# A change to a kernel

A Trainium2 kernel in raw Bass. Each change is traced through the code before it is run; then its result is given, and at the end why.

## The inputs

From the reference program:

~~~python
D_MODEL = 1024
BATCH = 1
SEQ = 512
DEPTH = 1
ATTN_HEADS = 8
HEAD_DIM = 64
ATTN_WIDTH = ATTN_HEADS * HEAD_DIM
CONV_WIDTH = D_MODEL - ATTN_WIDTH
CONV_KERNEL = 31
D_FF = 2816
FFN_KERNEL = 3
BLOCK_Q = 128
IN_WIDTH = 3 * ATTN_WIDTH + 2 * CONV_WIDTH
EPS = 1e-6
MIX_WIDTH = D_MODEL
HG_HEADS = 4
HG_DK = 128
HG_DV = 128
HG_KEY_WIDTH = HG_HEADS * HG_DK
HG_VAL_WIDTH = HG_HEADS * HG_DV
HG_CHUNK = 64
ATT_HEADS = 8
ATT_KV_HEADS = 2
ATT_GROUP = ATT_HEADS // ATT_KV_HEADS
ATT_HD = 64
ATT_Q_WIDTH = ATT_HEADS * ATT_HD
ATT_KV_WIDTH = ATT_KV_HEADS * ATT_HD
WINDOW = 128
ATT_BLOCK = 128
HG_COLS = 2 * HG_KEY_WIDTH + 2 * HG_VAL_WIDTH
ATT_COLS = ATT_Q_WIDTH + 2 * ATT_KV_WIDTH
IN_COLS = HG_COLS + ATT_COLS
CONV_W = 3
_drawn_inputs = setup_inputs
def setup_inputs(seed=0):
    out = dict(first_inputs(seed))
    for name, value in second_inputs(seed + 1).items():
        if name != "x":
            out[name + "_2"] = value
    return out
def setup_inputs(seed=0):
    import zlib
    import numpy as np
    out = dict(_drawn_inputs(seed))
    spreads = {}
    factors = {'norm1_g': 3.983,
     'q_norm_g': 8.0,
     'k_norm_g': 8.0,
     'conv_dw_b': 4.268,
     'conv_ln_g': 5.813,
     'conv_ln_b': 8.0,
     'norm2_g': 4.181,
     'ffn_dw_b': 8.0,
     'norm_mix_w_2': 3.323,
     'b_attn_2': 47.008,
     'hg_norm_w_2': 18.988,
     'sinks_2': 64.0,
     'norm_ffn_w_2': 12.406,
     'conv_b_2': 17.893,
     'final_norm_w_2': 22.957}
    for name, (base, spread) in spreads.items():
        noise = np.random.default_rng([zlib.crc32(name.encode()), seed]).standard_normal(out[name].shape)
        drawn = base * np.exp(spread * noise) if base else spread * noise
        out[name] = __import__('jax').numpy.asarray(drawn.astype(out[name].dtype))
    for name, factor in factors.items():
        out[name] = (out[name] * factor).astype(out[name].dtype)
    return out
~~~

## The kernel

This version passes the check below. Parts that the changes do not touch are left out, as marked.

~~~python
from contextlib import ExitStack
import concourse.bass as bass
from concourse import mybir
ALU = mybir.AluOpType
ACT = mybir.ActivationFunctionType
F32 = mybir.dt.float32
F32R = mybir.dt.float32r
I32 = mybir.dt.int32
AX = mybir.AxisListType
P = 128
SEQ = 512
TT = SEQ // P
DM = 1024
KD = DM // P
DFF = 2816
KF = DFF // P
NUP = KF // 2
# ... lines 18 to 23 left out
U_IN2, U_OUT2, U_UP2, U_DOWN2, U_END = 94, 116, 124, 168, 190
C_N1, C_N2, C_NM, C_NF = 0, 8, 16, 24
C_CB, C_LG, C_LB, C_LL, C_HG = 32, 36, 40, 44, 52
# ... lines 27 to 46 left out
):
    with ExitStack() as ctx:
        def sb(name, shape, dt=F32, stack=ctx):
            return stack.enter_context(nc.sbuf_tensor(name, shape, dt))
        def sem(name):
            return ctx.enter_context(nc.semaphore(name))
        xT = sb("xT", [P, KD, SEQ])
        h_hi = sb("h_hi", [P, KD, SEQ], F32R)
        h_lo = sb("h_lo", [P, KD, SEQ], F32R)
# ... lines 56 to 60 left out
        par = sb("par", [P, 4, P])
# ... lines 62 to 67 left out
        rbs = sb("rbs", [P, SEQ])
# ... lines 69 to 90 left out
        with ExitStack() as mid:
            m_hi = sb("m_hi", [P, 4, SEQ], F32R, stack=mid)
            m_lo = sb("m_lo", [P, 4, SEQ], F32R, stack=mid)
            kT = sb("kT", [P, 2, SEQ], stack=mid)
            vT = sb("vT", [P, SEQ], stack=mid)
            vt2 = sb("vt2", [P, TT, P], stack=mid)
            aq = sb("aq", [P, 4, SEQ], stack=mid)
            kk = sb("kk", [P, 4, SEQ], stack=mid)
            qq = sb("qq", [P, 4, SEQ], stack=mid)
            bb = sb("bb", [P, 4, SEQ], stack=mid)
            vh = sb("vh", [P, TT, SEQ], stack=mid)
            lmask = sb("lmask", [P, 7, P], I32, stack=mid)
            cmask = sb("cmask", [P, SEQ], stack=mid)
            band = sb("band", [P, 2 * P], stack=mid)
            lbt = sb("lbt", [P, 8, 4], stack=mid)
            with ExitStack() as sliding:
                sm = sb("sm", [P, 2, 4, 2 * P], stack=sliding)
                pT = sb("pT", [P, 2, 2, SEQ], stack=sliding)
                smx = sb("smx", [P, 2, 6, 4], stack=sliding)
            ee = sb("ee", [P, 3, SEQ], stack=mid)
            acc = sb("acc", [P, 2, TT, P], stack=mid)
            eb = sb("eb", [P, 3, P], stack=mid)
            kd = sb("kd", [P, 2, 3, P], stack=mid)
            qs = sb("qs", [P, 6, P], stack=mid)
            off = sb("off", [P, 2, 6, P], stack=mid)
        with ExitStack() as late:
            obuf = sb("obuf", [P, 8, SEQ], stack=late)
# ... lines 118 to 123 stand in the diff
        s_lo = sem("s_lo")
        s_used = sem("s_used")
        s_const = sem("s_const")
        s_cdve = sem("s_cdve")
        s_prow = sem("s_prow")
        s_xin = [sem(f"s_xin{t}") for t in range(TT)]
        s_g1 = sem("s_g1")
        s_g1p = sem("s_g1p")
        s_xr = sem("s_xr")
        s_xTa = sem("s_xTa")
        s_v0 = sem("s_v0")
        s_r0 = sem("s_r0")
        s_xs = sem("s_xs")
        s_pp = sem("s_pp")
        s_par = sem("s_par")
        s_xp = sem("s_xp")
        s_xT = sem("s_xT")
        s_ss0 = sem("s_ss0")
        s_x = sem("s_x")
# ... lines 143 to 147 left out
        s_diag = sem("s_diag")
        s_rb = sem("s_rb")
        s_rbs = sem("s_rbs")
        s_scaled = sem("s_scaled")
        s_ht = sem("s_ht")
        s_hhi = sem("s_hhi")
        s_hlo = sem("s_hlo")
# ... lines 155 to 171 left out
        s_w = sem("s_w")
        s_pv = sem("s_pv")
        s_mhi = sem("s_mhi")
        s_mlo = sem("s_mlo")
        s_chi = sem("s_chi")
        s_lsq = sem("s_lsq")
        s_mean = sem("s_mean")
        s_lc = sem("s_lc")
        s_ly = sem("s_ly")
        s_ls = sem("s_ls")
        s_clo = sem("s_clo")
        s_out = sem("s_out")
        s_t0 = sem("s_t0")
        s_tp = sem("s_tp")
        s_conv = sem("s_conv")
        s_silu = sem("s_silu")
        s_gv = sem("s_gv")
        s_ahi = sem("s_ahi")
# ... lines 190 to 195 stand in the diff
        s_gc = sem("s_gc")
        s_lb = sem("s_lb")
        s_sc = sem("s_sc")
        s_sm = sem("s_sm")
        s_mx = sem("s_mx")
        s_pe = sem("s_pe")
        s_den = sem("s_den")
        s_p = sem("s_p")
        s_tr = sem("s_tr")
        s_pT = sem("s_pT")
        s_po = sem("s_po")
        s_ohi = sem("s_ohi")
        s_olo = sem("s_olo")
        s_f = sem("s_f")
        s_lf = sem("s_lf")
        s_b = sem("s_b")
        s_dif = sem("s_dif")
        s_e = sem("s_e")
# ... lines 214 to 252 left out
        def is_down(u):
            return U_DOWN <= u < U_IN2 or U_DOWN2 <= u < U_END
        block = ctx.enter_context(nc.Block())
        @block.sync
        def _(sp):
# ... lines 258 to 275 left out
            for r0, a in ((C_N2, norm2_g), (C_NM, norm_mix_w_2), (C_NF, norm_ffn_w_2),
# ... lines 277 to 291 left out
            def up(gate, val, v0, u0):
                with sp.Fori(0, NUP) as i:
# ... lines 294 to 302 left out
            for n, c0 in enumerate((2560, 2048, 2304, 512, 768, 0, 256, 1024, 1280, 1536, 1792)):
                pair(U_IN2 // 2 + n, cols(w_in_2, c0))
# ... lines 305 to 314 left out
        def _(pool):
# ... lines 316 to 339 left out
            def rest(at, i=0):
                pool.wait_ge(s_hi, at + 4 * i + 1)
                down = is_down(at)
                pool.tensor_tensor(unit_view(w_lo, at, down), unit_raw(at, down),
                                   unit_view(w_hi, at, down).bitcast(F32), ALU.subtract).then_inc(s_lo, 1)
# ... lines 345 to 365 left out
            rests(U_OUT, 4)
            inverse_root(1)
            def add_squares(n, m):
                pool.wait_ge(s_sq, 8 * (n - 1) + m + 1)
                if m > 1:
                    pool.wait_ge(s_acc, 5 * (n - 1) + m - 1)
                pool.tensor_tensor(htmp[:, 0, :], htmp[:, 0, :], sq[:, m % 2, :], ALU.add).then_inc(s_acc, 1)
            def projected(n, u0):
                for m in range(KD - 1):
                    rests(u0 + m, 1)
                    if 1 <= m <= 5:
                        add_squares(n, m)
            projected(1, U_OUT + 4)
            inverse_root(2)
            rests(U_UP + 3, 1)
            rests(U_UP + 4, 40)
            rests(U_DOWN, 22)
            rests(U_IN2, 2)
# ... lines 384 to 389 stand in the diff
            def link(ins):
                steps[1] += 1
                ins.then_inc(s_gc, 1)
                pool.wait_ge(s_gc, steps[1])
            link(pool.memset(lmask[:], 0))
            for lv in range(7):
                m = 1 << lv
                upper = lmask[:, lv, :].rearrange("p (n two m) -> p n two m", two=2, m=m)[:, :, 1, :]
                n = P // (2 * m)
                link(pool.memset(upper, 1))
                link(pool.affine_select(out=upper, in_=upper, compare_op=ALU.is_ge, fill=0, base=0,
                                        pattern=[[-2 * m, n], [0, m]], channel_multiplier=1))
                link(pool.affine_select(out=upper, in_=upper, compare_op=ALU.is_ge, fill=0, base=m - 1,
                                        pattern=[[2 * m, n], [0, m]], channel_multiplier=-1))
            link(pool.memset(cmask[:], 1.0))
            link(pool.memset(cmask[:, 0:SEQ:P], 0.0))
            link(pool.memset(band[:], 0.0))
            link(pool.affine_select(out=band[:, 0:P], in_=band[:, 0:P], compare_op=ALU.is_gt, fill=NEG, base=0,
# ... lines 408 to 411 left out
            rests(U_IN2 + 6, 12)
# ... lines 413 to 417 left out
            for i in range(32):
# ... lines 419 to 422 left out
                if i == 8:
                    rests(U_IN2 + 18, 4)
                if i - 1 in FILL[4:]:
                    rests(U_OUT2 + FILL[4:].index(i - 1), 1)
# ... lines 427 to 436 left out
        def _(act):
# ... lines 438 to 440 left out
            def lead(at, i=0):
                act.wait_ge(s_raw[(at // 2) % 2], 16 * (at // 4 + 1) + 16 * i)
                if at >= 4:
                    act.wait_ge(s_used, at + 4 * i - 3)
                down = is_down(at)
                act.activation(unit_view(w_hi, at, down), unit_raw(at, down), ACT.Copy).then_inc(s_hi, 1)
# ... lines 447 to 449 left out
            lead(0)
            for half in range(2):
                act.wait_ge(s_xr, 2 * TT - 1 + half)
                act.activation(xT[:, 4 * half:4 * half + 4, (TT - 1) * P:], chunks(ps[:, 2 + half, :]),
                               ACT.Copy).then_inc(s_xTa, 1)
            act.wait_ge(s_par, 1)
            for k in range(KD):
                if k == 1:
                    lead(1)
                act.wait_ge(s_xp, k + 1)
                act.activation(h_hi[:, k, :], ps[:, 4 + k % 4, :], ACT.Copy,
                               scale=par[:, 0, C_N1 + k:C_N1 + k + 1]).then_inc(s_hhi, 1)
            lead(2)
            lead(3)
            def norm_hi(n):
                for k in range(KD):
                    act.wait_ge(s_ht, k + 1)
                    act.activation(h_hi[:, k, :], htmp[:, k % 2, :], ACT.Copy).then_inc(s_hhi, 1)
            def gain_hi(n, gcol):
                act.wait_ge(s_x, 8 * n)
                for k in range(KD):
                    act.activation(h_hi[:, k, :], xT[:, k, :], ACT.Copy,
                                   scale=par[:, 0, gcol + k:gcol + k + 1]).then_inc(s_hhi, 1)
            for i in range(2):
                for c in range(4):
                    u = 4 * i + c
                    act.wait_ge(s_used, u + 1)
                    if c < 2:
                        act.activation(cy[:, 2 * i + c, :], ps[:, c, :], ACT.Sigmoid).then_inc(s_take, 1)
                    else:
                        act.activation(glu[:, 2 * i + c - 2, PAD:PAD + SEQ], ps[:, c, :], ACT.Copy).then_inc(s_take, 1)
                    lead(u + 4)
            def take_qk(u, bank):
                act.wait_ge(s_used, u + 1)
                act.activation(qk[:, QK_TILE[u], :], ps[:, bank, :], ACT.Copy).then_inc(s_take, 1)
# ... lines 485 to 487 left out
            def scale_root(g):
# ... lines 489 to 491 left out
                act.activation(nvar[:, 1, :], nvar[:, 1, :], ACT.Exp, scale=-0.5).then_inc(s_qr, 1)
            def value(t):
                if t < TT - 1:
                    act.wait_ge(s_vt, t + 1)
                else:
                    act.wait_ge(s_used, 16)
                act.activation(vtok[:, t, :], ps[:, t, :], ACT.Copy).then_inc(s_vc, 1)
            def front(h):
# ... lines 500 to 505 left out
                act.activation(z, z, ACT.Exp, scale=-1.0).then_inc(s_ab, 1)
                act.wait_ge(s_ab, 2 * h + 2)
                act.activation(z, z, ACT.Ln, bias=1.0).then_inc(s_l, 1)
# ... lines 509 to 511 left out
            def attended_hi(p):
                act.wait_ge(s_pv, p + 1)
                act.activation(h_hi[:, p, :], ps[:, 7, :], ACT.Copy).then_inc(s_mhi, 1)
            for u in range(8, 12):
                take_qk(u, u % 4)
                lead(u + 4)
# ... lines 518 to 522 left out
            lead(16)
            lead(17)
            front(0)
            front(1)
            lead(18)
            lead(19)
# ... lines 529 to 542 left out
            lead(20)
            lead(21)
# ... lines 545 to 559 left out
            lead(22)
            weights(6)
            lead(23)
            weights(7)
            for c in range(CT):
                act.wait_ge(s_ly, c + 1)
                act.activation(cy[:, c, :], cy[:, c, :], ACT.Silu, scale=par[:, 0, C_LG + c:C_LG + c + 1],
                               bias=par[:, 0, C_LB + c:C_LB + c + 1]).then_inc(s_ls, 1)
            attended_hi(3)
            for c in range(CT):
                act.wait_ge(s_ls, c + 1)
                act.activation(h_hi[:, CT + c, :], cy[:, c, :], ACT.Copy).then_inc(s_chi, 1)
            def squares(n, m):
                act.wait_ge(s_x, 8 * (n - 1) + m + 1)
# ... lines 574 to 577 left out
                act.activation(sq[:, m % 2, :] if m else htmp[:, 0, :], xT[:, m, :], ACT.Square).then_inc(s_sq, 1)
            def projected(n, u0, gcol):
                for m in range(KD - 1):
                    lead(u0 + m)
# ... lines 582 to 584 left out
                lead(u0 + KD - 1)
            projected(1, U_OUT + 4, C_N2)
            def ffn(lay, u0, wcol, bcol):
                def quad(i, leads, wait=True):
                    j0 = KF * lay + 2 * i
                    def tap0(c):
                        act.activation(cv[:, c, :], ps[:, c, :], ACT.Identity,
                                       scale=par[:, 1 + lay, bass.ds(2 * KF + 2 * i + c, 1)],
                                       bias=par[:, 0, bass.ds(bcol + 2 * i + c, 1)]).then_inc(s_t0, 1)
# ... lines 594 to 596 left out
                    def hi(c):
                        act.wait_ge(s_gv, j0 + c + 1)
                        act.activation(a_hi[:, bass.ds(2 * i + c, 1), :].rearrange("p a n -> p (a n)"),
                                       cv[:, c, :], ACT.Copy).then_inc(s_ahi, 1)
                    for c in range(4):
                        act.wait_ge(s_used, u0 + 4 * i + c + 1)
                        if c < 2:
                            act.wait_ge(s_scaled, 2 * j0 + c + 1)
# ... lines 605 to 608 left out
                        if c >= 1 and c < 3:
                            silu(c - 1)
                        if c == 3:
                            hi(0)
                    hi(1)
                quad(0, lambda c: lead(u0 + 4 + c), wait=lay > 0)
                with act.Fori(1, NUP - 1) as i:
                    quad(i, lambda c: lead(u0 + 4 + c, i))
                quad(NUP - 1, lambda c: lead(u0 + 4 * NUP + c))
            def final_gain(m):
                act.wait_ge(s_sq, 8 * 3 + m + 1)
                act.activation(xT[:, m, :], xT[:, m, :], ACT.Copy, scale=par[:, 0, C_FN + m:C_FN + m + 1]).then_inc(s_gx, 1)
            def down(n, u0, more):
                with act.Fori(0, 4) as i:
                    for c in range(4):
                        act.wait_ge(s_used, u0 + 4 * i + c + 1)
                        lead(u0 + 4 + c, i)
                for c in range(16, KF - 2):
                    if c < KF - 4 or more:
# ... lines 628 to 633 stand in the diff
                    lead(u0 + KF + 2)
                    lead(u0 + KF + 3)
            ffn(0, U_UP, 1, C_FB)
            down(2, U_DOWN, True)
            norm_hi(2)
            def bias(c):
                return par[:, 0, C_BA + c:C_BA + c + 1]
# ... lines 641 to 653 stand in the diff
                lead(U_IN2 + 6 + c)
                if c == 1:
                    act.wait_ge(s_vtp, 1)
                    act.activation(vt2[:].rearrange("p t n -> p (t n)"), ps[:, 6, :], ACT.Copy).then_inc(s_vt2, 1)
            table(6)
            act.wait_ge(s_lb, 3)
            act.activation(lbt[:, 1:3, :], lbt[:, 1:3, :], ACT.Exp).then_inc(s_lb, 1)
            def o_hi(n):
                b, g = n // 2, n % 2
                act.wait_ge(s_po, n + 1)
                act.activation(m_hi[:, 2 * g:2 * g + 2, b * P:(b + 1) * P],
                               ps[:, 6, 0:2 * P].rearrange("p (j q) -> p j q", j=2), ACT.Copy).then_inc(s_ohi, 1)
            def exponentials(n):
                p, w = sm[:, n % 2], smx[:, n % 2]
                lo = P if n < 2 else 0
                act.wait_ge(s_mx, 4 * n + 4)
                for a in range(4):
                    act.activation(p[:, a, lo:], p[:, a, lo:], ACT.Exp, bias=w[:, 1, a:a + 1],
                                   accum_out=w[:, 3, a:a + 1]).then_inc(s_pe, 1)
                act.activation(w[:, 2, :], w[:, 2, :], ACT.Exp).then_inc(s_pe, 1)
            exponentials(0)
            for n in range(8):
# ... lines 676 to 679 left out
                if n < 4:
                    take(6 + n, kk[:, n, :], ps[:, n, :])
                else:
                    take(6 + n, qq[:, n - 4, :], ps[:, n - 4, :], scale=float(P) ** -0.5)
                lead(U_IN2 + 10 + n)
                for half in range(1 if n < 2 else 0, 2):
# ... lines 686 to 688 left out
                    act.activation(pT[:, n % 2, half, :], ps[:, 6 + half, :], ACT.Copy).then_inc(s_pT, 1)
                if n == 5:
                    act.wait_ge(s_take2, 10)
# ... lines 692 to 704 left out
            def after(i):
                j, lv = i // 8, i % 8
                if lv == 2:
# ... lines 708 to 710 left out
                    act.activation(htmp[:, j % 2, :], ps[:, 6, :], ACT.Copy).then_inc(s_oc, 1)
                    act.wait_ge(s_oc, 2 * j + 1)
                    act.activation(sq[:, j % 2, :], htmp[:, j % 2, :], ACT.Square).then_inc(s_oc, 1)
            def copy_between(j):
# ... lines 715 to 717 left out
                act.activation(off[:, j % 2, 0:4, :].rearrange("p c n -> p (c n)"), ps[:, 6, :], ACT.Copy).then_inc(s_ofc, 1)
                act.activation(off[:, j % 2, 4:6, :].rearrange("p c n -> p (c n)"), ps[:, 7, 0:2 * P], ACT.Copy).then_inc(s_ofc, 1)
            for i in range(32):
# ... lines 721 to 730 left out
                if i in FILL:
                    t = FILL.index(i)
                    if t < 3:
                        act.wait_ge(s_vh, t + 1)
                        act.activation(vh[:, t, :], ps[:, t, :], ACT.Copy).then_inc(s_take2, 1)
                    elif t == 3:
                        act.wait_ge(s_used, U_IN2 + 18)
                        act.activation(vh[:, t, :], ps[:, t, :], ACT.Copy).then_inc(s_take2, 1)
                        for c in range(4):
                            lead(U_IN2 + 18 + c)
                    else:
                        take(14 + t, aq[:, t - 4, :], ps[:, t - 4, :])
                        lead(U_OUT2 + t - 4)
            copy_between(3)
            act.wait_ge(s_take2, 22)
            for j in range(4):
                act.activation(aq[:, j, :], aq[:, j, :], ACT.Silu).then_inc(s_gsil, 1)
            after(26)
            for j in range(4):
                act.wait_ge(s_g2, j + 1)
                act.activation(h_hi[:, j, :], kk[:, j, :], ACT.Copy).then_inc(s_g2hi, 1)
# ... lines 752 to 756 left out
            for n in range(1, 8, 2):
                t, half, bank = OUT_TILES[n]
                act.wait_ge(s_ft, n + 1)
                act.activation(obuf[:, n, :], ps[:, bank, :], ACT.Copy, scale=rstd[:, t:t + 1]).then_inc(s_fin2, 1)
        @block.vector
        def _(dve):
# ... lines 763 to 767 left out
            def raw(n):
                t, half = n // 2, n % 2
                dve.wait_ge(s_xr, n + 1)
                dve.tensor_copy(xT[:, 4 * half:4 * half + 4, t * P:(t + 1) * P], chunks(ps[:, n % 4, :])).then_inc(s_xT, 1)
# ... lines 772 to 777 left out
            raw(0)
            raw(1)
            token_variance(0)
            raw(2)
            raw(3)
            token_variance(1)
            dve.wait_ge(s_g1p, 1)
            dve.tensor_copy(par[:, 0, 0:KD], ps[:, 7, 0:KD]).then_inc(s_par, 1)
            token_scale(0)
            token_variance(2)
            raw(4)
            token_scale(1)
            token_variance(3)
            raw(5)
            token_scale(2)
            token_scale(3)
            def rest(at):
                dve.wait_ge(s_hi, at + 1)
                dve.tensor_tensor(unit_view(w_lo, at, False), unit_raw(at, False),
                                  unit_view(w_hi, at, False).bitcast(F32), ALU.subtract).then_inc(s_lo, 1)
            for k in range(KD):
# ... lines 799 to 801 left out
                dve.scalar_tensor_tensor(h_lo[:, k, :], ps[:, 4 + k % 4, :], par[:, 0, C_N1 + k:C_N1 + k + 1],
                                         h_hi[:, k, :].bitcast(F32), ALU.mult, ALU.subtract).then_inc(s_hlo, 1)
# ... lines 804 to 808 left out
            for t, n in enumerate(PROWS):
                c = KD if t == 0 else 0
                dve.wait_ge(s_pp, len(PROWS))
                dve.tensor_copy(par[:, t, c:n], ps[:, 3, t * P + c:t * P + n]).then_inc(s_par, 1)
            dve.wait_ge(s_par, 5)
            dve.tensor_scalar(gq8[:], par[:, 0, C_QG:C_QG + 1], 0.125, None, ALU.mult).then_inc(s_cdve, 1)
            def spread(n):
                dve.wait_ge(s_rstd, n)
                dve.tensor_tensor(diag[:], ident[:, None, :].to_broadcast([P, TT, P]),
                                  rstd[:, :, None].to_broadcast([P, TT, P]), ALU.mult).then_inc(s_diag, 1)
            def variance(src, div):
                dve.tensor_scalar(stat[:], src, 1.0 / div, EPS, ALU.mult, ALU.add).then_inc(s_var, 1)
            def normalize(n, rb_n, gcol, bank):
                def rest(k):
                    dve.wait_ge(s_hhi, KD * n + k + 1)
                    dve.tensor_tensor(h_lo[:, k, :], htmp[:, k % 2, :], h_hi[:, k, :].bitcast(F32),
                                      ALU.subtract).then_inc(s_hlo, 1)
                dve.wait_ge(s_rb, rb_n)
                for k in range(KD):
                    if k >= 2:
                        dve.wait_ge(s_hlo, KD * n + k - 1)
                    dve.scalar_tensor_tensor(htmp[:, k % 2, :], xT[:, k, :], par[:, 0, gcol + k:gcol + k + 1],
# ... lines 831 to 834 left out
            def gain_lo(n, gcol):
                for k in range(KD):
                    dve.wait_ge(s_hhi, KD * n + k + 1)
                    dve.scalar_tensor_tensor(h_lo[:, k, :], xT[:, k, :], par[:, 0, gcol + k:gcol + k + 1],
                                             h_hi[:, k, :].bitcast(F32), ALU.mult, ALU.subtract).then_inc(s_hlo, 1)
# ... lines 840 to 846 left out
            def tap(i, n, c):
                j = 2 * i + c
                total = ps[:, 6 + c, :] if i == 0 else cy[:, j, :]
                if n == 0:
                    dve.tensor_scalar(total, glu[:, j, 0:SEQ], par[:, 3, j:j + 1],
                                      par[:, 0, C_CB + j:C_CB + j + 1], ALU.mult, ALU.add).then_inc(s_tap, 1)
                    return
                dve.wait_ge(s_tap, 2 * CK * i + 2 * n + c - 1)
                dve.scalar_tensor_tensor(cy[:, j, :] if n == PAD else total, glu[:, j, n:n + SEQ],
                                         par[:, 3, 4 * n + j:4 * n + j + 1], total,
# ... lines 857 to 870 left out
            def scale_qk(n):
                g, j = n // 4, GROUPS[n // 4][n % 4]
                w = gq8[:, 0:1] if j < 4 else par[:, 0, C_KG:C_KG + 1]
# ... lines 874 to 876 left out
            def head(h):
# ... lines 878 to 883 left out
                dve.tensor_tensor(sp_lo[:, h % 2, :], z, sp_hi[:, h % 2, :].bitcast(F32),
                                  ALU.subtract).then_inc(s_spl, 1)
            def attended_lo(p):
                dve.wait_ge(s_mhi, p + 1)
                dve.tensor_tensor(h_lo[:, p, :], ps[:, 7, :], h_hi[:, p, :].bitcast(F32),
                                  ALU.subtract).then_inc(s_mlo, 1)
# ... lines 890 to 918 left out
            for c in range(CT):
                dve.tensor_tensor(cy[:, c, :], cy[:, c, :], ps[:, 6, :], ALU.subtract).then_inc(s_lc, 1)
# ... lines 921 to 926 left out
            spread(1)
# ... lines 928 to 931 left out
            for c in range(CT):
                dve.wait_ge(s_chi, c + 1)
                dve.tensor_tensor(h_lo[:, CT + c, :], cy[:, c, :], h_hi[:, CT + c, :].bitcast(F32),
                                  ALU.subtract).then_inc(s_clo, 1)
            def residual(m, bank, sem, value):
                dve.wait_ge(sem, value)
                dve.tensor_tensor(xT[:, m, :], xT[:, m, :], ps[:, bank, :], ALU.add).then_inc(s_x, 1)
            def norm(n, rb_n, gcol):
                dve.wait_ge(s_stat, STATS[n] + 3)
                variance(ps[:, 4, 0:TT], DM)
                if gcol is not None:
                    spread(rb_n)
                    normalize(n, rb_n, gcol, 5)
            def norm_later(n, rb_n, gcol, lay):
# ... lines 946 to 948 left out
                spread(rb_n)
                if lay:
                    dve.wait_ge(s_scaled, 4 * NUP)
                dve.wait_ge(s_rb, rb_n)
                dve.tensor_copy(rbs[:], ps[:, 5, :]).then_inc(s_rbs, 1)
                dve.wait_ge(s_rbs, lay + 1)
            for m in range(KD):
                residual(m, OUT_BANK[m], s_used, U_OUT + m + 1)
            norm_later(1, 2, C_N2, 0)
            def ffn(lay):
                def quad(i):
                    j0 = KF * lay + 2 * i
                    def scaled(c):
                        dve.wait_ge(s_used, (U_UP2 if lay else U_UP) + 4 * i + c + 1)
                        dve.tensor_tensor(ps[:, c, :], ps[:, c, :], rbs[:], ALU.mult).then_inc(s_scaled, 1)
                    for c in range(2):
                        w = 1 + lay
                        scaled(c)
                        dve.wait_ge(s_t0, j0 + c + 1)
                        dve.scalar_tensor_tensor(cv[:, c, 1:], ps[:, c, 0:SEQ - 1],
                                                 par[:, w, bass.ds(KF + 2 * i + c, 1)], cv[:, c, 1:],
                                                 ALU.mult, ALU.add).then_inc(s_tp, 1)
                        dve.wait_ge(s_tp, j0 + c + 1)
                        dve.scalar_tensor_tensor(cv[:, c, 2:], ps[:, c, 0:SEQ - 2],
                                                 par[:, w, bass.ds(2 * i + c, 1)], cv[:, c, 2:],
                                                 ALU.mult, ALU.add).then_inc(s_conv, 1)
                    for c in range(2):
                        scaled(2 + c)
                        dve.wait_ge(s_silu, j0 + c + 1)
                        dve.wait_ge(s_scaled, 2 * j0 + 3 + c)
                        dve.tensor_tensor(cv[:, c, :], cv[:, c, :], ps[:, 2 + c, :], ALU.mult).then_inc(s_gv, 1)
                    for c in range(2):
                        dve.wait_ge(s_ahi, j0 + c + 1)
                        dve.tensor_tensor(a_lo[:, bass.ds(2 * i + c, 1), :].rearrange("p a n -> p (a n)"),
                                          cv[:, c, :],
                                          a_hi[:, bass.ds(2 * i + c, 1), :].rearrange("p a n -> p (a n)").bitcast(F32),
# ... lines 985 to 997 stand in the diff
            link(dve.tensor_tensor(lbt[:, 1, :], l0, lbt[:, 0, :], ALU.subtract), s_lb)
            link(dve.tensor_tensor(lbt[:, 2, :], l1, lbt[:, 0, :], ALU.subtract), s_lb)
            def o_lo(n):
                b, g = n // 2, n % 2
                dve.wait_ge(s_ohi, n + 1)
                dve.tensor_tensor(m_lo[:, 2 * g:2 * g + 2, b * P:(b + 1) * P],
                                  ps[:, 6, 0:2 * P].rearrange("p (j q) -> p j q", j=2),
                                  m_hi[:, 2 * g:2 * g + 2, b * P:(b + 1) * P].bitcast(F32),
                                  ALU.subtract).then_inc(s_olo, 1)
            def pairs(t):
                return t.rearrange("p (h j) -> p h j", h=2)
            dve.wait_ge(s_gc, GC)
            dve.wait_ge(s_sink, 16)
            def maxima(n):
                g = n % 2
                p, w = sm[:, n % 2], smx[:, n % 2]
                lo = P if n < 2 else 0
                dve.wait_ge(s_sc, n + 1)
# ... lines 1016 to 1019 left out
                dve.scalar_tensor_tensor(p[:, :, lo:], src[:, :, lo:], 0.125,
                                         band[:, None, lo:].to_broadcast([P, 4, 2 * P - lo]),
                                         ALU.mult, ALU.add).then_inc(s_sm, 1)
                dve.wait_ge(s_sm, n + 1)
                link(dve.tensor_reduce(w[:, 0, :], p[:, :, lo:], AX.X, ALU.max), s_mx)
# ... lines 1025 to 1027 left out
                link(dve.tensor_tensor(pairs(w[:, 2, :]), sink, pairs(w[:, 0, :]), ALU.subtract), s_mx)
            maxima(0)
            for n in range(8):
                p, w = sm[:, n % 2], smx[:, n % 2]
                lo = P if n < 2 else 0
# ... lines 1033 to 1035 left out
                dve.tensor_tensor(p[:, :, lo:], p[:, :, lo:],
                                  w[:, 5, :, None].to_broadcast([P, 4, 2 * P - lo]), ALU.mult).then_inc(s_p, 1)
# ... lines 1038 to 1057 left out
            def exponents(i):
# ... lines 1059 to 1063 left out
                dve.tensor_tensor(e[:, :, 0, :], middle, b[:, :, 0, :], ALU.subtract)
                dve.tensor_tensor(e[:, :, 1, :], b[:, :, 1, :], middle, ALU.subtract).then_inc(s_dif, 1)
# ... lines 1066 to 1083 left out
            def decays(j):
# ... lines 1085 to 1087 left out
                dve.tensor_tensor(kd[:, j % 2], b[:, 0:3, P - 1:P].to_broadcast([P, 3, P]), b[:, 0:3, :],
                                  ALU.subtract).then_inc(s_of, 1)
# ... lines 1090 to 1103 left out
            def after(i):
# ... lines 1105 to 1108 left out
                if lv == 5:
                    spread(4 + j)
                if lv == 7:
                    dve.wait_ge(s_rb, 4 + j)
                    dve.scalar_tensor_tensor(kk[:, j, :], htmp[:, j % 2, :], par[:, 0, C_HG:C_HG + 1],
# ... lines 1114 to 1131 left out
            def gated(j):
                dve.wait_ge(s_gsil, j + 1)
                dve.wait_ge(s_yn, j + 1)
                dve.tensor_tensor(kk[:, j, :], kk[:, j, :], aq[:, j, :], ALU.mult).then_inc(s_g2, 1)
            def gated_lo(j):
                dve.wait_ge(s_g2hi, j + 1)
                dve.tensor_tensor(h_lo[:, j, :], kk[:, j, :], h_hi[:, j, :].bitcast(F32),
                                  ALU.subtract).then_inc(s_g2lo, 1)
# ... lines 1140 to 1148 left out
            for m in range(KD):
                residual(m, m % 4, s_used, U_OUT2 + m + 1)
            norm_later(3, 8, C_NF, 1)
            ffn(1)
            down(1, U_END)
            norm(4, 9, None)
            dve.wait_ge(s_rstd, 9)
            for n in range(0, 8, 2):
                t, half, bank = OUT_TILES[n]
                dve.wait_ge(s_ft, n + 1)
                dve.tensor_scalar(obuf[:, n, :], ps[:, bank, :], rstd[:, t:t + 1], None,
                                  ALU.mult).then_inc(s_fin, 1)
        @block.tensor
        def _(pe):
            def unit_mms(bank, at, k, first, last, hi=h_hi, lo=h_lo, used=False):
                whi, wlo = (unit_view(w, at, False)[:, k, :] for w in (w_hi, w_lo))
                pe.matmul(ps[:, bank, :], whi, hi[:, k, :], start=first, stop=False, skip_group_check=True)
                pe.matmul(ps[:, bank, :], whi, lo[:, k, :], start=False, stop=False, skip_group_check=True)
                mm = pe.matmul(ps[:, bank, :], wlo, hi[:, k, :], start=False, stop=last, skip_group_check=True)
                if used:
                    mm.then_inc(s_used, 1)
            def unit(at, bank, i=0, order=range(KD)):
# ... lines 1171 to 1184 stand in the diff
                pair_first(at, n, (0, 1))
                for c in (2, 3):
                    free(c)
                    unit(at + c, c)
            pe.wait_ge(s_const, 4)
            for n in range(2 * TT):
                t, half = n // 2, n % 2
                if half == 0:
                    pe.wait_ge(s_xin[t], 16)
                if n >= 4:
                    pe.wait_ge(s_xT, n - 3)
                for f in range(4):
                    m = 4 * half + f
                    mm = pe.transpose(ps[:, n % 4, f * P:(f + 1) * P], xtok[:, t, m * P:(m + 1) * P], ident[:])
                mm.then_inc(s_xr, 1)
                if n == 3:
                    pe.wait_ge(s_g1, 16)
                    pe.transpose(ps[:, 7, 0:KD], prow[C_N1:C_N1 + KD, 0, :], ident[0:KD, 0:KD]).then_inc(s_g1p, 1)
            def scaled_transposes(m):
                if m == 3:
                    pe.wait_ge(s_par, 1)
                if m >= 4:
                    pe.wait_ge(s_hlo, m - 3)
# ... lines 1208 to 1214 left out
            def spread(n, bank):
                pe.wait_ge(s_diag, n)
                pe.matmul(ps[:, bank, :], ones[:], diag[:].rearrange("p t n -> p (t n)"),
                          start=True, stop=True, skip_group_check=True).then_inc(s_rb, 1)
            pe.wait_ge(s_lo, 1)
            for k in range(KD):
                pe.wait_ge(s_hlo, k + 1)
                for c in range(2):
                    if k == 0 and c == 1:
                        pe.wait_ge(s_lo, 2)
                    unit_mms(c, U_IN + c, k, k == 0, k == KD - 1, used=(k == KD - 1))
# ... lines 1226 to 1231 left out
            unit(U_IN + 2, 2)
            pe.wait_ge(s_par, 5)
            unit(U_IN + 3, 3)
            for u in range(4, 12):
                pe.wait_ge(s_take, u - 3)
                unit(U_IN + u, u % 4)
            def values(t, done, ks=range(KD)):
                for k in ks:
                    for n, (a, w) in enumerate(((h_hi, w_hi), (h_lo, w_hi), (h_hi, w_lo))):
# ... lines 1241 to 1243 left out
                if ks[-1] == KD - 1:
                    mm.then_inc(done, 1) if t < TT - 1 else mm.then_inc(s_used, 4)
# ... lines 1246 to 1256 left out
            def scores(heads):
# ... lines 1258 to 1260 left out
                for b in range(4):
                    for h in heads:
                        j, lo = h // 2, 64 * (h % 2)
                        pe.matmul(zps(h)[:, ZOFF[b]:ZOFF[b] + ZLEN[b]], qk[lo:lo + 64, 4 + j, b * P:(b + 1) * P],
                                  qk[lo:lo + 64, j, b * P:SEQ], start=(b != 3), stop=False, skip_group_check=True)
# ... lines 1266 to 1280 left out
            def outputs(p):
# ... lines 1282 to 1284 left out
                for b in range(4):
                    for h in (2 * p, 2 * p + 1):
                        lo = 64 * (h % 2)
                        mm = pe.matmul(ps[lo:lo + 64, 7, b * P:SEQ], vtok[:, b, h * 64:(h + 1) * 64],
# ... lines 1289 to 1296 left out
            def part(u, bank, ks):
                pe.wait_ge(s_lo, U_IN + u + 1)
                for k in ks:
                    unit_mms(bank, U_IN + u, k, k == 0, k == KD - 1, used=(k == KD - 1))
            def mix(m, ks, first, last):
                pe.wait_ge(s_lo, U_OUT + m + 1)
                for k in ks:
                    unit_mms(OUT_BANK[m], U_OUT + m, k, first and k == ks[0], last and k == ks[-1],
                             used=(last and k == ks[-1]))
# ... lines 1306 to 1364 left out
            spread(1, 6)
# ... lines 1366 to 1370 left out
            def stream_sums(n, m):
                if m == 5:
                    pe.wait_ge(s_acc, 5 * n)
                    sums(4, htmp[:, 0, :], True, False)
                else:
                    pe.wait_ge(s_sq, 8 * (n - 1) + m + 1)
                    sums(4, sq[:, m % 2, :], False, m == KD - 1)
# ... lines 1378 to 1380 left out
            for m in range(4, KD):
                if m >= 6:
                    pe.wait_ge(s_x, m - 5)
                if m < KD - 1:
                    mix(m, range(KD), True, True)
                else:
                    mix(m, range(1), True, False)
                    stream_sums(1, 5)
                    mix(m, range(1, KD), False, True)
            stream_sums(1, 6)
            def ffn(lay, u0, n, rb_n):
                pe.wait_ge(s_x, 16 * lay + 8)
                pair_first(u0, n, (0, 1), {3: lambda: stream_sums(n, 7)})
                pe.wait_ge(s_lo, u0 + 3)
                for k in range(KD):
                    if k == 4:
                        spread(rb_n, 5)
                    unit_mms(2, u0 + 2, k, k == 0, k == KD - 1, used=(k == KD - 1))
                unit(u0 + 3, 3)
                with pe.Fori(1, NUP) as i:
                    for c in range(4):
                        pe.wait_ge(s_conv if c < 2 else s_gv, KF * lay + 2 * i + c % 2 - 1)
                        unit(u0 + c, c, i)
            def down(lay, u0, n, m_done, between=lambda: None):
                def product(at, k, m, first=False):
                    hi, lo = (a[:, bass.ds(k, 1), :].rearrange("p a n -> p (a n)") for a in (a_hi, a_lo))
                    whi, wlo = (unit_view(w, at, True) for w in (w_hi, w_lo))
                    for w, a, st in ((whi, hi, first), (whi, lo, False), (wlo, hi, False)):
# ... lines 1409 to 1411 left out
                def ktile(at, k, i=0, first=False):
                    pe.wait_ge(s_lo, at + 4 * i + 1)
                    pe.wait_ge(s_alo, KF * lay + k + 1)
                    for m in range(KD):
                        if first and m == 4:
                            pe.wait_ge(s_conv, KF * (lay + 1))
                        if first and m == 6:
                            pe.wait_ge(s_gv, KF * (lay + 1))
                        mm = product(at, k, m, first)
                    mm.then_inc(s_used, 1)
                pe.wait_ge(s_rbs, lay + 1)
                for c in range(4):
                    ktile(u0 + c, c, first=(c == 0))
                with pe.Fori(1, 5) as i:
                    for c in range(4):
                        ktile(u0 + c, 4 * i + c, i)
                pe.wait_ge(s_lo, u0 + KF)
                pe.wait_ge(s_alo, KF * (lay + 1))
                for m in range(KD):
                    for k in (KF - 2, KF - 1):
                        mm = product(u0 + k, k, m)
                        if m == KD - 1:
                            mm.then_inc(s_used, 1)
# ... lines 1435 to 1452 stand in the diff
                    mm.then_inc(s_vtp, 1)
            def sliding_scores(n):
                b, g = n // 2, n % 2
                if n:
                    pe.wait_ge(s_sm, n)
                for a in range(4):
                    half, tile = a % 2, 2 * g + a // 2
                    k0 = max(b - 1, 0) * P
                    kn = (b + 1) * P - k0
                    o = ps[:, 4 + half, (a // 2) * 2 * P:(a // 2 + 1) * 2 * P][:, 2 * P - kn:]
                    mm = pe.matmul(o, aq[64 * half:64 * half + 64, tile, b * P:(b + 1) * P],
                                   kT[64 * half:64 * half + 64, (half + g) % 2, k0:k0 + kn],
                                   start=(a < 2), stop=True, skip_group_check=True)
                mm.then_inc(s_sc, 1)
            def sliding_transposes(n):
                pe.wait_ge(s_p, n + 1)
                if n:
                    pe.wait_ge(s_olo, n)
# ... lines 1471 to 1485 left out
            pe.wait_ge(s_take2, 6)
# ... lines 1487 to 1489 left out
            for n in range(8):
# ... lines 1491 to 1494 left out
                pe.wait_ge(s_take2, n + 3)
                unit(U_IN2 + 6 + n, n % 4)
# ... lines 1497 to 1525 left out
            def after(i):
                j, lv = i // 8, i % 8
                if lv == 1:
                    pe.wait_ge(s_ofc, 2 * j + 2)
                    pe.wait_ge(s_cp, 8 * j + 8)
                    pe.wait_ge(s_take2, 18)
# ... lines 1532 to 1544 left out
                if lv == 6:
                    spread(4 + j, 7)
            def unit2(m, ks, first, last):
                for k in ks:
                    t_hi, t_lo, at = (h_hi, h_lo, k) if k < 4 else (m_hi, m_lo, k - 4)
# ... lines 1550 to 1553 left out
                if last:
                    mm.then_inc(s_used, 1)
            def attention_part(m):
                pe.wait_ge(s_take2, 19 + m)
                pe.wait_ge(s_lo, U_OUT2 + m + 1)
                unit2(m, (4, 5, 6, 7), True, False)
            def fill(i):
# ... lines 1561 to 1568 left out
                if t < 4:
                    if i == 0:
                        pe.wait_ge(s_lo, U_IN2 + 18)
                    pe.wait_ge(s_take2, 10 + t + 1)
                    values(t, s_vh, ks)
                else:
                    at = U_IN2 + 14 + t
                    pe.wait_ge(s_lo, at + 1)
                    pe.wait_ge(s_take2, 14 + t - 3)
                    for k in ks:
                        unit_mms(t - 4, at, k, k == 0, k == KD - 1, used=(k == KD - 1))
# ... lines 1580 to 1597 left out
            for m in range(KD):
                if m < 4:
                    unit2(m, (3,), False, True)
                else:
                    pe.wait_ge(s_x, 16 + m - 3)
                    pe.wait_ge(s_lo, U_OUT2 + m + 1)
                    unit2(m, (4, 5, 6, 7, 0), True, False)
                    if m == KD - 1:
                        stream_sums(3, 5)
                    unit2(m, (1, 2, 3), False, True)
            stream_sums(3, 6)
            ffn(1, U_UP2, 3, 8)
            def result(n):
# ... lines 1611 to 1613 left out
                else:
                    pe.wait_ge(s_x, 24 + (bank - 4) % 8 + 1)
                for f in range(4):
                    m = 4 * half + f
                    pe.wait_ge(s_gx, m + 1)
                    mm = pe.transpose(ps[:, bank, f * P:(f + 1) * P], xT[:, m, t * P:(t + 1) * P], ident[:])
# ... lines 1620 to 1644 left out
~~~

## The check

Each version is built for the chip and then run in the instruction-level simulator with its race detector on. The run must end, and the outputs must be finite and agree with the reference within bounds. A version can fail by a data race, a semaphore race, a deadlock, NaN or inf, wrong values, a read of memory that it has not written, or a refusal by the build. The simulator fills memory that was never written with NaN and refuses most reads of bytes that still belong to an earlier tile. The race detector takes semaphore waits and drains, with what follows from them, as order. Queue order serves between TensorE's matmuls and transposes, except in the row-tile case below; on another engine it does not order a compute instruction's write after an earlier compute instruction's read, whatever the distance. It also counts as data races, when nothing orders them, two engines on one PSUM bank and 32-partition quadrant, reads included; two matmuls from different row tiles of one tiling mode into one bank and quadrant; and two Pool instructions in which different Q7 cores both read or both write the same 16 partitions, the cores being counted from each operand's start partition. A wait on an engine's compute instruction covers its earlier compute instructions. Most reads of SBUF or PSUM bytes last written under another tensor's name are refused, padding included.

## Change 1, to the kernel above

~~~diff
--- before.py
+++ after.py
@@ -118,6 +118,7 @@
         a_hi = sb("a_hi", [P, KF, SEQ], F32R)
         a_lo = sb("a_lo", [P, KF, SEQ], F32R)
         cv = sb("cv", [P, 2, SEQ])
+        u_hi, u_lo = a_hi[:, 12:12 + KD, :], a_lo[:, 0:KD, :]
         ps = ctx.enter_context(nc.psum_tensor("ps", [P, 8, SEQ], F32))
         s_raw = [sem(f"s_raw{n}") for n in range(2)]
         s_hi = sem("s_hi")
@@ -190,6 +191,9 @@
         s_alo = sem("s_alo")
         s_sink = sem("s_sink")
         s_take2 = sem("s_take2")
+        s_uhi = sem("s_uhi")
+        s_ulo = sem("s_ulo")
+        s_kv = sem("s_kv")
         s_ks = sem("s_ks")
         s_vtp = sem("s_vtp")
         s_vt2 = sem("s_vt2")
@@ -384,6 +388,7 @@
             for m in range(1, 6):
                 add_squares(2, m)
             inverse_root(3)
+            pool.wait_ge(s_diag, 3)
             rests(U_IN2 + 2, 4)
             pool.wait_ge(s_used, U_IN2)
             steps = [s_gc, 0]
@@ -628,6 +633,9 @@
                         lead(u0 + c + 4)
                 for m in range(KD):
                     squares(n, m)
+                    if n == 2:
+                        act.activation(u_hi[:, m, :], xT[:, m, :], ACT.Copy,
+                                       scale=par[:, 0, C_NM + m:C_NM + m + 1]).then_inc(s_uhi, 1)
                     if n == 4 and m:
                         final_gain(m - 1)
                 if more:
@@ -641,13 +649,15 @@
             def take(n, out_ap, in_ap, func=ACT.Copy, **kw):
                 act.wait_ge(s_used, U_IN2 + n + 1)
                 act.activation(out_ap, in_ap, func, **kw).then_inc(s_take2, 1)
+            lead(U_IN2 + 4)
+            act.wait_ge(s_kv, 2)
             take(0, kT[:, 0, :], ps[:, 2, :], ACT.Identity, bias=bias(4))
+            act.wait_ge(s_kv, 3)
             take(1, vT[:], ps[:, 3, :], ACT.Identity, bias=bias(5))
             act.wait_ge(s_take2, 1)
             for half in range(2):
                 act.dma_start(kT[64 * half:64 * half + 64, 1, :],
                               kT[64 - 64 * half:128 - 64 * half, 0, :]).then_inc(s_ks, 16)
-            lead(U_IN2 + 4)
             lead(U_IN2 + 5)
             for c in range(4):
                 take(2 + c, aq[:, c, :], ps[:, c, :], ACT.Identity, bias=bias(c))
@@ -985,13 +995,29 @@
                                           ALU.subtract).then_inc(s_alo, 1)
                 with dve.Fori(0, NUP) as i:
                     quad(i)
+            RAW_LO = (1, 3, 4, 6)
+            def raw_lo(k):
+                dve.wait_ge(s_uhi, k + 1)
+                dve.scalar_tensor_tensor(u_lo[:, k, :], xT[:, k, :], par[:, 0, C_NM + k:C_NM + k + 1],
+                                         u_hi[:, k, :].bitcast(F32), ALU.mult, ALU.subtract).then_inc(s_ulo, 1)
             def down(lay, end):
                 for m in range(KD - 1):
                     residual(m, (m + 4) % 8, s_out, (KD - 1) * lay + m + 1)
+                    if lay == 0 and m in RAW_LO:
+                        raw_lo(RAW_LO.index(m))
                 residual(KD - 1, 3, s_used, end)
+                if lay == 0:
+                    for k in range(len(RAW_LO), KD):
+                        raw_lo(k)
             ffn(0)
             down(0, U_IN2)
             norm(2, 3, C_NM)
+            dve.wait_ge(s_scaled, 4 * NUP)
+            dve.tensor_copy(rbs[:], ps[:, 5, :]).then_inc(s_kv, 1)
+            dve.wait_ge(s_kv, 1)
+            for n in range(2):
+                dve.wait_ge(s_used, U_IN2 + n + 1)
+                dve.tensor_tensor(ps[:, 2 + n, :], ps[:, 2 + n, :], rbs[:], ALU.mult).then_inc(s_kv, 1)
             l0, l1 = (par[:, 0, C_LL + 4 * r:C_LL + 4 * r + 4] for r in range(2))
             dve.wait_ge(s_par, 2)
             link(dve.tensor_tensor(lbt[:, 0, :], l0, l1, ALU.max), s_lb)
@@ -1171,14 +1197,18 @@
                 pe.wait_ge(s_lo, at + 4 * i + 1)
                 for n, k in enumerate(order):
                     unit_mms(bank, at, k, n == 0, n == KD - 1, used=(n == KD - 1))
-            def pair_first(at, n, banks, before=None):
+            def pair_first(at, n, banks, before=None, raw=False):
                 pe.wait_ge(s_lo, at + 2)
+                hi, lo = (u_hi, u_lo) if raw else (h_hi, h_lo)
                 for k in range(KD):
                     if before and k in before:
                         before[k]()
-                    pe.wait_ge(s_hlo, KD * n + k + 1)
+                    if raw:
+                        pe.wait_ge(s_ulo, k + 1)
+                    else:
+                        pe.wait_ge(s_hlo, KD * n + k + 1)
                     for c in range(2):
-                        unit_mms(banks[c], at + c, k, k == 0, k == KD - 1, used=(k == KD - 1))
+                        unit_mms(banks[c], at + c, k, k == 0, k == KD - 1, hi, lo, used=(k == KD - 1))
             def first_quad(at, n, free):
                 for c in range(2):
                     free(c)
@@ -1435,18 +1465,21 @@
                     if m < KD - 1:
                         mm.then_inc(s_out, 1)
                 between()
-                for m in (5, 6, 7):
-                    stream_sums(m_done, m)
+                if lay:
+                    for m in (5, 6, 7):
+                        stream_sums(m_done, m)
             ffn(0, U_UP, 1, 2)
             down(0, U_DOWN, 1, 2)
-            spread(3, 5)
-            pe.wait_ge(s_x, 16)
-            pair_first(U_IN2, 2, (2, 3))
-            for c in range(4):
-                if c >= 2:
-                    pe.wait_ge(s_take2, c - 1)
+            def norm_sums():
+                for m in (5, 6, 7):
+                    stream_sums(2, m)
+            pe.wait_ge(s_x, 15)
+            pair_first(U_IN2, 2, (2, 3), {1: norm_sums, 3: lambda: spread(3, 5)}, raw=True)
+            pair_first(U_IN2 + 2, 2, (0, 1))
+            for c in range(2, 4):
+                pe.wait_ge(s_take2, c - 1)
                 unit(U_IN2 + 2 + c, c)
-                if c == 0:
+                if c == 2:
                     pe.wait_ge(s_take2, 2)
                     for t in range(TT):
                         mm = pe.transpose(ps[:, 6, t * P:(t + 1) * P], vT[:, t * P:(t + 1) * P], ident[:])
~~~

### Trace

1. Hunks in order.
- Aliases: `u_hi = a_hi[:, 12:20, :]`, `u_lo = a_lo[:, 0:8, :]`.
- New semaphores: `s_uhi`, `s_ulo`, `s_kv`.
- Pool: `wait_ge(s_diag, 3)` before `rests(U_IN2 + 2, 4)`.
- ACT `down`, n == 2: after each `squares`, `u_hi[m] = gain * xT[m]`, incrementing `s_uhi`.
- ACT takes 0 and 1: new waits on `s_kv` 2 and 3; `lead(U_IN2 + 4)` moves ahead of take 0.
- DVE `down`, lay 0: `raw_lo(k)` interleaved at m = 1, 3, 4, 6, the rest after residual 7. After `norm(2, ...)`, `rbs` is copied from bank 5 and banks 2 and 3 are multiplied by it.
- PE `pair_first`: a `raw` option reading `u_hi`/`u_lo`, waiting on `s_ulo`.
- PE: the sums of layer 0 leave `down` and become a hook; `spread(3, 5)` becomes a hook; `s_x` 16 becomes 15; U_IN2+2 and +3 run as a pair on banks 0 and 1.

2. Aliases over live data. PE `down(0)` reads `a_hi` and `a_lo`. Its k-tiles 0..3, then `Fori(1, 5)` with `4 * i + c`, reach k = 19. The final loop reads only k = 20 and 21. ACT writes `u_hi[0]` (index 12) after `s_x` >= 9, which DVE increments after `s_out` >= 1, which PE increments in that final loop. A wait on that product covers the earlier k-tiles. `u_hi` covers 12..19 and `u_lo` 0..7, so neither touches 20 or 21. This reuse is ordered.

3. Does `raw_lo` read before its data exists? k = 0 is called after residual 1, k = 1 after residual 3, k = 2 after residual 4, k = 3 after residual 6. Each waits `s_uhi >= k + 1`; ACT gives that after `s_x >= 8 + k + 1`. Residual k precedes in every case, so no cycle arises there. Operands are SBUF with a per-partition pointer scalar, legal for VectorE.

4. Can the PE hooks deadlock? With k = 0 issued, `norm_sums` waits `s_acc` 10 (five Pool adds for n = 2), then squares 6 and 7. Square 7 needs `s_x` 16, given by DVE residual 7, which waits `s_used` 94, raised by PE at the end of `down`. Those are all reachable. `spread(3, 5)` at k = 3 needs `s_diag` 3; DVE reaches it after `raw_lo(4..7)` and `norm`'s wait on the sums. `raw_lo(7)` needs `s_uhi` 8, an ACT increment that follows square 7. No cycle.

5. Which PSUM banks are free when PE starts the raw pair? DVE reads them by
`residual(m, (m + 4) % 8, s_out, ...)` for m = 0..6: banks 4, 5, 6, 7, 0, 1, 2. Then `residual(KD - 1, 3, s_used, end)` reads bank 3. `s_x` stands at 8 before `down(0)`: eight residuals of U_OUT. So m = 0 gives 9, m = 6 gives 15, m = 7 gives 16.

6. PE now runs `pe.wait_ge(s_x, 15)` and `pair_first(U_IN2, 2, (2, 3), ..., raw=True)`. At k = 0 no hook stands in `before` (keys 1 and 3). Then `pe.wait_ge(s_ulo, 1)`, then `unit_mms` into bank 2 and into bank 3 with `start=first` true. `s_x` 15 covers residual 6, that is bank 2. Residual 7, the reader of bank 3, is not covered.

7. Could another wait before that matmul cover residual 7?
- `s_ulo` 1 comes from `raw_lo(0)`, which DVE issues after residual 1. Not residual 7.
- `s_lo >= U_IN2 + 2` = 96 comes from Pool `rests(U_IN2, 2)`, which stands ahead of the n = 2 `add_squares`. Those need `lead(94)` and `lead(95)`. In ACT `down`, c = 19 leads `u0 + 23` = 95, ahead of the squares loop. `lead(95)` waits `s_used` 92, raised by k-tile 19. Not residual 7.
- Between the last product and the pair, `between` is the default that does nothing, and the sums are skipped for lay 0. Formerly they stood there, and the `s_x` 16 wait also stood there.
- The hook at k = 1 does wait indirectly for `s_x` 16 through square 7, yet it comes after both k = 0 groups.
So nothing orders the first bank 3 write after the DVE read of bank 3.

8. Timing by hand: DVE order after residual 6 is `raw_lo(3)`, then residual 7. PE is released by residual 6's increment. PE then writes bank 2 and bank 3 while DVE has a whole 512-column `raw_lo(3)` to run before residual 7, provided PE has finished `down`, which its own order gives. The k = 0 write overwrites the down product of tile 7 before or during its read. The Trainium skill's PSUM page states that a TensorE write and a VectorE access on one bank and quadrant at once is a collision, and that the guard must be per bank. The race detector counts this pair. The stream value would also be wrong, but the unordered access is met first.

9. Remaining places. `rbs` copy: bank 5 is written by `spread(3, 5)`, and DVE has waited `s_rb` 3 in `normalize`. The multiply of bank 2 or 3 waits `s_used` 95 or 96 and ACT takes wait `s_kv` 2 or 3; ordered.

10. `lead(U_IN2 + 4)` = `lead(98)` waits `s_used` 95, raised by the raw pair's last k, so it does not block. The new pair on banks 0 and 1 follows `s_x` 15, covering residuals 4 and 5. Unit U_IN2+4 in bank 2 waits `s_take2` 1. These close.

11. Weighing: one fault, on every schedule for a detector that goes by waits: PE's k = 0 matmul into bank 3 against DVE's residual 7 read of bank 3, left open by `s_x` 15 in place of 16. Wrong values would follow from the same gap, but the race is expected to be reported first. The forecast is a data race on PSUM bank 3.

Verdict before the run: it fails with a data race (chance of passing: 4 in 100).

### Result

The version failed with a data race.

~~~text
PsumBankConflict: PSUM bank conflict (core 0): DVE READ(ps) and the earlier PE WRITE(ps) both use PSUM bank 3, partitions 0-31, and nothing orders them: the earlier instruction is PE instruction #2629 and engine DVE is only synchronized with PE instructions through #2623.
Prior Instruction I-5085 :  PE Matmult out=[dt.float32@ps_set+1536:[[4096, 128], [1, 512]]] in=[dt.float32r@a_hi_set+6144:[[11264, 128], [1, 512]], dt.float32r@w_lo_set+3072:[[4096, 128], [1, 128]]] start_tensor_calc=False stop_tensor_calc=False tile_size=(128, 128) tile_position=(0, 0) 
Current Instruction I-2604 : DVE TensorTensor wait:S[s_used]>=94 out=[dt.float32@xT_set+3584:[[4096, 128], [1, 512]]] in=[dt.float32@xT_set+3584:[[4096, 128], [1, 512]], dt.float32@ps_set+1536:[[4096, 128], [1, 512]]] op=AluOpType.add  update:S[s_x]++1
~~~

## Trying a fix

Step 6 found it: PE I-5085 writes bank 3 (`ps_set+1536`) from `a_hi_set+6144`, which is `u_hi` tile 0, while DVE I-2604, waiting `s_used` 94, is residual 7. `s_x` 15 stops one residual short; the pair needs 16.

~~~diff
--- before.py
+++ after.py
@@ -1474,5 +1474,5 @@
                 for m in (5, 6, 7):
                     stream_sums(2, m)
-            pe.wait_ge(s_x, 15)
+            pe.wait_ge(s_x, 16)
             pair_first(U_IN2, 2, (2, 3), {1: norm_sums, 3: lambda: spread(3, 5)}, raw=True)
             pair_first(U_IN2 + 2, 2, (0, 1))
~~~

Residual 7 raises `s_x` to 16 after reading bank 3, so both first groups follow their readers. It needs only `s_used` 94 and `raw_lo(3)`, which wait for nothing in the pair. Reuse of `u_lo` bytes by the masks is ordered through `s_hi` 100 and `s_used` 96, if the overlay is as the printed lines show. Left-out waits in `squares` and `inverse_root` are the remaining risk, a small one. Chance of passing: 86 in 100.

The patched version passed the check.

The run confirms that `s_x` 16 closes the race and that no deadlock, second fault or wrong value follows in the simulator; the patched version was not run on a chip. The patch cures the fault. It gives up the overlap of the k = 0 groups with residual 7: bank 2's group, whose reader `s_x` 15 already covered, now waits for it as well. The raw pair ahead of the norm, the hooks and the aliases stay. A narrower place exists in the printed code: keep `s_x` 15 ahead of the pair and wait for 16 only between bank 2's and bank 3's k = 0 groups; that was not run.

One sentence of the try is to be corrected: the masks do not reuse bytes of `u_lo`. `a_hi` and `a_lo` are allocated after `mid` and `late` have closed, so, if freed space is reused from its start, `u_lo` lies 44 to 60 KiB past the base of `mid`, under `qq`, `bb` and `vh`, while `lmask` starts at 64 KiB.

## Why change 1 failed

Before the change, `pe.wait_ge(s_x, 16)` stood ahead of any matmul of the pair and covered the last readers of both banks. The rule is in the message and in the Trainium skill's PSUM page: a TensorE write and a VectorE access of one bank and quadrant must be ordered. By that page the chip raises `PSUM_COLLISION` and the reader mostly gets wrong data when they overlap, and an early `start` matmul would also destroy the unread product (not run).

The trace in hindsight. Steps 5 to 7 decided it, and they hold: the bank order of the residuals, the count that each leaves in `s_x`, and no other wait reaching residual 7 before k = 0. The early timing in step 8 is an estimate, and the overwritten stream value was not run. The patched version, which keeps the `a_hi`/`a_lo` aliases and the hooks, supports the closings of steps 2 to 4 for the simulator. No second fault was named.

To carry over. When a wait count before a group of matmuls is lowered so that they start sooner, list the last access by another engine to each PSUM bank and quadrant they write and the count it raises, and check that it is covered before the first matmul there, not by a hook that fires later in the loop.
